# A change to a kernel

A Trainium2 kernel in raw Bass. Each change is traced through the code before it is run; then its result is given, and at the end why.

## The inputs

From the reference program:

~~~python
D_MODEL = 1024
BATCH = 1
SEQ = 128
DEPTH = 1
DEC_BATCH = 1
DEC_SEQ = 512
PAST_LEN = 256
GRID_W = 64
D_CONV = 512
CONV_K = 31
D_MLSTM = 512
N_HEADS = 4
HEAD_DIM = D_MLSTM // N_HEADS
CHUNK = 64
N_GROUPS = 4
EXPERTS_PER_GROUP = 4
N_EXPERTS = N_GROUPS * EXPERTS_PER_GROUP
TOP_K_IN_GROUP = 2
D_EXPERT = 256
N_ADA = 6
EPS = 1e-6
N_IN = 2 * D_CONV + 4 * D_MLSTM + 4 * N_HEADS + 2 * D_MODEL
kernel_name = 'hybrid_conv_mlstm_hmoe_diffusion_step'
_drawn_inputs = setup_inputs
def setup_inputs(seed: int = 0) -> dict:
    key = jax.random.key(seed)
    ks = jax.random.split(key, 32)
    nrm = lambda k, shape, s: jax.random.normal(k, shape, jnp.float32) * s
    D = D_MODEL
    f_bias = jnp.linspace(3.0, 6.0, N_HEADS, dtype=jnp.float32)
    gate_sel = jnp.array([0.0, 1.0], jnp.float32)[None, None, :, None]
    b_gates = nrm(ks[12], (DEPTH, 2, 2, N_HEADS), 0.1) + gate_sel * f_bias
    return {
        'x_prompt': nrm(ks[0], (BATCH, SEQ, D), 1.0),
        'x_sample': nrm(ks[1], (DEC_BATCH, DEC_SEQ, D), 1.0),
        'state_C': nrm(ks[2], (DEC_BATCH, DEPTH, 2, N_HEADS, HEAD_DIM, HEAD_DIM), 0.3),
        'state_n': nrm(ks[3], (DEC_BATCH, DEPTH, 2, N_HEADS, HEAD_DIM), 0.3),
        'state_m': nrm(ks[4], (DEC_BATCH, DEPTH, 2, N_HEADS), 0.5),
        'c': nrm(ks[5], (DEC_BATCH, D), 1.0),
        'c_ctx': nrm(ks[6], (D,), 1.0),
        'norm1_g': 1.0 + nrm(ks[7], (DEPTH, D), 0.05),
        'w_ada': nrm(ks[8], (DEPTH, D, N_ADA * D), 0.5 * D ** -0.5),
        'b_ada': nrm(ks[9], (DEPTH, N_ADA * D), 0.02),
        'w_in': nrm(ks[10], (DEPTH, D, N_IN), D ** -0.5),
        'b_in': nrm(ks[11], (DEPTH, N_IN), 0.02),
        'b_gates': b_gates,
        'w_dw': nrm(ks[13], (DEPTH, CONV_K, D_CONV), CONV_K ** -0.5),
        'b_dw': nrm(ks[14], (DEPTH, D_CONV), 0.02),
        'conv_ln_g': 1.0 + nrm(ks[15], (DEPTH, D_CONV), 0.05),
        'conv_ln_b': nrm(ks[16], (DEPTH, D_CONV), 0.02),
        'w_conv_out': nrm(ks[17], (DEPTH, D_CONV, D), D_CONV ** -0.5),
        'mlstm_hn_g': 1.0 + nrm(ks[18], (DEPTH, D_MLSTM), 0.05),
        'w_mlstm_out': nrm(ks[19], (DEPTH, D_MLSTM, D), D_MLSTM ** -0.5),
        'w_o': nrm(ks[20], (DEPTH, D, D), D ** -0.5),
        'norm2_g': 1.0 + nrm(ks[21], (DEPTH, D), 0.05),
        'w_rg': nrm(ks[22], (DEPTH, D, N_GROUPS), D ** -0.5),
        'b_rg': nrm(ks[23], (DEPTH, N_GROUPS), 0.01),
        'w_re': nrm(ks[24], (DEPTH, D, N_EXPERTS), D ** -0.5),
        'b_re': nrm(ks[25], (DEPTH, N_EXPERTS), 0.01),
        'w_e_gate': nrm(ks[26], (DEPTH, N_EXPERTS, D, D_EXPERT), D ** -0.5),
        'w_e_up': nrm(ks[27], (DEPTH, N_EXPERTS, D, D_EXPERT), D ** -0.5),
        'w_e_down': nrm(ks[28], (DEPTH, N_EXPERTS, D_EXPERT, D), D_EXPERT ** -0.5),
        'norm_final_g': 1.0 + nrm(ks[29], (D,), 0.05),
    }
def setup_inputs(seed=0):
    import zlib
    import numpy as np
    out = dict(_drawn_inputs(seed))
    spreads = {}
    factors = {'state_C': 8.0,
     'state_n': 8.0,
     'state_m': 8.0,
     'b_dw': 8.0,
     'conv_ln_g': 6.649,
     'conv_ln_b': 7.014,
     'mlstm_hn_g': 8.0,
     'norm2_g': 2.88,
     'b_rg': 8.0,
     'b_re': 7.197}
    for name, (base, spread) in spreads.items():
        noise = np.random.default_rng([zlib.crc32(name.encode()), seed]).standard_normal(out[name].shape)
        drawn = base * np.exp(spread * noise) if base else spread * noise
        out[name] = __import__('jax').numpy.asarray(drawn.astype(out[name].dtype))
    for name, factor in factors.items():
        out[name] = (out[name] * factor).astype(out[name].dtype)
    return out
~~~

## The kernel

This version passes the check below. Parts that the changes do not touch are left out, as marked.

~~~python
from contextlib import ExitStack
import concourse.bass as bass
from concourse import mybir
P = 128
D = 1024
KT = D // P
TP, TL = 128, 512
T = TP + TL
NT = T // P
HALF = T // 2
H, HD = 4, 128
DI = H * HD
# ... lines 13 to 21 left out
YW = UW - 2 * PADW
NE, GE, NG = 16, 4, 4
DE = 256
# ... lines 25 to 30 stand in the diff
QS = HD ** -0.5
NEG = -1e30
F32, F32R, BF16, I32 = mybir.dt.float32, mybir.dt.float32r, mybir.dt.bfloat16, mybir.dt.int32
ALU = mybir.AluOpType
ACT = mybir.ActivationFunctionType
AX = mybir.AxisListType.X
MUL, ADD, SUB, MAX, MIN = ALU.mult, ALU.add, ALU.subtract, ALU.max, ALU.min
# ... lines 38 to 44 left out
    def z(kind, n, with_ada=True):
# ... lines 46 to 55 left out
    for kind, n in (("v", 2), ("k", 2), ("q", 2), ("gma", 4), ("o", 2)):
# ... lines 57 to 65 left out
UNITS = units()
G0 = len(UNITS)
# ... lines 68 to 71 left out
    for kind, i in UNITS:
# ... lines 73 to 75 left out
        elif kind in ZKINDS:
# ... lines 77 to 87 left out
def build(nc, a, out):
    top = ExitStack()
    block_stack = ExitStack()
    def sem(name):
        return top.enter_context(nc.semaphore(name))
    def keep(name, shape, dt=F32):
# ... lines 94 to 100 stand in the diff
    onesb = keep("onesb", [P, P], BF16)
    mask = keep("mask", [P, 2, P], BF16)
# ... lines 103 to 113 left out
    rms = keep("rms", [P, 32])
    bqs = keep("bqs", [P, CT])
    lgs = keep("lgs", [P, CT])
    raw = keep("raw", [P, NRAW, CH])
    wh0 = keep("wh0", [P, 3, CH], F32R)
    wl0 = keep("wl0", [P, 3, CH], F32R)
    K = 1024
    spans = []
    def place(name, at, shape, dt=F32):
        with ExitStack() as s:
            if at:
                s.enter_context(nc.sbuf_tensor(f"gap_{name}", [P, int(at)], mybir.dt.uint8))
            t = s.enter_context(nc.sbuf_tensor(name, shape, dt))
        return t
# ... lines 128 to 136 left out
    CV0 = 100 * K + 256
# ... lines 138 to 173 left out
    sgb = place("sgb", 40 * K, [P, KT, T])
    hmt = place("hmt", VT0, [P, H, T])
    ml = place("ml", 40 * K, [P, KT, T], F32R)
    mh = place("mh", SG0, [P, KT, T], F32R)
    mrg = place("mrg", SM0, [P, 2, 2, T])
# ... lines 179 to 185 stand in the diff
    R0 = CV0 + 8 * K
    lg = place("lg", R0, [P, NT, 20])
    wr = place("wr", R0 + 512, [P, KT, 20])
    rb = place("rb", R0 + 1536, [P, 20])
    iota = place("iota", R0 + 2 * K, [P, P])
# ... lines 191 to 207 stand in the diff
    wl1 = place("wl1", 44 * K, [P, 3, CH], F32R)
    xh = place("xh", 68 * K, [P, 2, KT, P], F32R)
    xl = place("xl", 76 * K, [P, 2, KT, P], F32R)
    xg = place("xg", 84 * K, [P, 2, D])
# ... lines 212 to 226 stand in the diff
    flat = psum[:, :, :].rearrange("p b n -> p (b n)")
    x_in, vec_in, gw_in, late_in = sem("x_in"), sem("vec_in"), sem("gw_in"), sem("late_in")
    state_in = [sem(f"state_in{i}") for i in range(2)]
    raw_in = [sem(f"raw_in{i}") for i in range(NRAW)]
# ... lines 231 to 237 left out
    dve_step = sem("dve_step")
# ... lines 239 to 261 left out
        sem(n) for n in ("hn_inv", "hn_rstd", "hn_scaled", "hn_pe", "hmt_done"))
    o_done = sem("o_done")
    conv_step, ln_pe, ln_cent, ln_sq, ln_inv, ln_rstd, ln_norm, ln_y = (
        sem(n) for n in ("conv_step", "ln_pe", "ln_cent", "ln_sq", "ln_inv", "ln_rstd", "ln_norm", "ln_y"))
# ... lines 266 to 270 left out
    gb_pe, gb_free, gb_dve = sem("gb_pe"), sem("gb_free"), sem("gb_dve")
    bsc_done = sem("bsc_done")
    x2_in, x2_done = sem("x2_in"), sem("x2_done")
# ... lines 274 to 293 stand in the diff
             (V_LB, a["conv_ln_b"][0]), (V_HN, a["mlstm_hn_g"][0])]
    def wsrc(kind, i):
        if kind == "ada":
            return a["w_ada"][0, :, i * 256:(i + 1) * 256].rearrange("(k p) n -> p k n", p=P)
        if kind in WCOL:
            c = WCOL[kind] + i * 256
            return a["w_in"][0, :, c:c + 256].rearrange("(k p) n -> p k n", p=P)
        if kind in ("wc", "wm"):
# ... lines 302 to 312 left out
    def raw_owner(g):
        return (g - G0) % 3
    def raw_landed(eng, g):
        eng.wait_ge(raw_in[g % NRAW], 16 * (g // NRAW + 1))
    VEC_IN = 16 * (len(VROWS) + 1)
    GATE_IN = 16 * 8 + 32
    def chunk_used(eng, g):
        kind, i = UNITS[g]
        if TILES_OF[g]:
            eng.wait_ge(z_done, TILES_OF[g][-1][0] + 1)
        elif kind in ("wc", "wm"):
            eng.wait_ge(ab_done, 8 * (i + 1))
        else:
            eng.wait_ge(wo_done, NT * (i + 1))
    def split_matmuls(pe, dst, pairs):
        n = 3 * len(pairs)
        k = 0
        for lh, ll, rh, rl in pairs:
            for left, right in ((lh, rh), (lh, rl), (ll, rh)):
                mm = pe.matmul(dst, left, right, start=(k == 0), stop=(k == n - 1))
                k += 1
        return mm
    def load_mod(eng, j):
        if j >= 2:
            eng.wait_ge(gb_pe, 4 * (j - 1))
        eng.dma_start(mk[0:4, j % 2, :], mod_d[:, j * D:(j + 1) * D]).then_inc(gb_in[j % 2], 16)
# ... lines 339 to 345 stand in the diff
            act.wait_ge(h2_pe, 2 * t + q + 1)
            act.activation(h2t[:, t % 2, 4 * q:4 * q + 4, :],
                           psum[:, (2 * t + q) % 4, :].rearrange("p (k n) -> p k n", k=4), ACT.Copy).then_inc(h2_ev, 1)
    def routing(dve, then):
        four = lambda n: r1[:, n, 0:80].rearrange("p (t g e) -> p t g e", t=NT, g=NG)
        full = lambda n: r1[:, n, 0:80].rearrange("p (t e) -> p t e", t=NT)
        col = lambda n: r1[:, n, 0:NT]
        over = lambda ap, w: ap.unsqueeze(2).to_broadcast([P, NT, w])
# ... lines 354 to 367 left out
        then(dve.scalar_tensor_tensor(out=plane(10, GE), in0=plane(9, GE), scalar=NEG, in1=plane(7, GE), op0=MUL, op1=ADD))
# ... lines 369 to 382 left out
        pos, q, cnt, ov, incl, base, blk, s = full(2), full(6), r1[:, 7, 0:NE], r1[:, 8, 0:NE], r1[:, 9, 0:NE], r1[:, 10, 0:NE], full(11), full(12)
# ... lines 384 to 392 left out
        then(dve.scalar_tensor_tensor(out=base, in0=base, scalar=float(NE - 1), in1=iota[:, 0:NE], op0=ADD, op1=SUB))
# ... lines 394 to 398 left out
        then(dve.scalar_tensor_tensor(out=s, in0=q, scalar=-float(CAP), in1=pos, op0=MUL, op1=ADD))
        for i, hot in enumerate((13, 14)):
            then(dve.tensor_tensor(full(15), full(hot), blk, MUL))
            then(dve.tensor_reduce(col(16), full(15), AX, ADD))
            then(dve.tensor_tensor(full(15), full(hot), s, MUL))
            then(dve.tensor_reduce(col(17), full(15), AX, ADD))
            then(dve.scalar_tensor_tensor(out=col(18), in0=col(16), scalar=float(CAP), in1=col(17), op0=MUL, op1=ADD))
# ... lines 406 to 458 stand in the diff
        for t in range(NT):
            src = a["x_prompt"][0] if t == 0 else a["x_sample"][0, (t - 1) * P:t * P, :]
            sp.dma_start(x5[:, t, :], src).then_inc(x_in, 16)
        for g, (kind, i) in enumerate(UNITS):
            if g >= NRAW:
# ... lines 464 to 487 stand in the diff
        pool.memset(identb[:, :], 0.0).then_inc(consts, 1)
        pool.memset(ones[:, :], 1.0).then_inc(consts, 1)
# ... lines 490 to 517 left out
    def _(pe):
        def turn(dst, src, n=P):
            return pe.transpose(dst, src, ident[0:n, 0:n])
# ... lines 521 to 545 left out
        def gemm(tile, wh, wl, hook=None):
# ... lines 547 to 643 left out
        for g, (kind, i) in enumerate(UNITS):
# ... lines 645 to 684 left out
        for half in range(2):
# ... lines 686 to 688 left out
            for m in range(4):
                for br in range(2):
# ... lines 691 to 697 left out
                    for k in range(4):
                        cols = slice(k * 512 + m * P, k * 512 + (m + 1) * P)
# ... lines 700 to 716 left out
        for i in range(4):
            g = UNIT_AT["wo", i]
            pe.wait_ge(lo_done, g + 1)
            for t in range(NT):
                n = NT * i + t
                if n >= 4:
                    pe.wait_ge(wo_free, n - 3)
                elif n < 2:
                    pe.wait_ge(ab_free, 16)
                for k in range(KT):
# ... lines 727 to 729 left out
                    w_hi, w_lo = (w[:, g % 3, k * 256:(k + 1) * 256] for w in (wh0, wl0))
# ... lines 731 to 733 left out
                mm.then_inc(wo_done, 1)
        for t in range(NT):
            pe.wait_ge(h2_dve, t + 1)
            for q in range(2):
                n = 2 * t + q
                if n >= 4:
                    pe.wait_ge(h2_ev, n - 3)
# ... lines 741 to 747 stand in the diff
                pe.wait_ge(gb_free, 16)
            else:
                pe.wait_ge(lg_free, t)
            for k in range(KT):
                mm = pe.matmul(psum[:, 4, 0:20], h2t[:, t % 2, k, :], wr[:, k, :], start=(k == 0), stop=(k == KT - 1))
            mm.then_inc(lg_done, 1)
        pe.wait_ge(picked, 1)
        for t in range(NT):
            for s in range(t):
                pe.matmul(psum[:, 5, t * NE:(t + 1) * NE], onesb[:, :], picks[:, s, :], start=(s == 0), stop=False)
            pe.matmul(psum[:, 5, t * NE:(t + 1) * NE], upper[:, :], picks[:, t, :], start=(t == 0), stop=True)
        for t in range(NT):
            mm = pe.matmul(psum[:, 5, NT * NE:(NT + 1) * NE], onesb[:, :], picks[:, t, :], start=(t == 0),
                           stop=(t == NT - 1))
# ... lines 762 to 803 stand in the diff
                cols = lambda w, j: w[:, 2, j * D + q * 512:j * D + (q + 1) * 512]
# ... lines 805 to 810 stand in the diff
            raw_landed(act, g)
            if g >= 3:
                chunk_used(act, g - 3)
            act.activation(wh0[:, g % 3, :], raw[:, g % NRAW, :], ACT.Copy).then_inc(hi_done, 1)
# ... lines 815 to 988 left out
        for g, (kind, i) in enumerate(UNITS):
# ... lines 990 to 1006 left out
            if kind == "wc":
# ... lines 1008 to 1010 left out
                if i == 1:
# ... lines 1012 to 1016 left out
                    for t in range(NT):
                        src = a["x_prompt"][0] if t == 0 else a["x_sample"][0, (t - 1) * P:t * P, :]
                        act.dma_start(x2[:, t, :], src).then_inc(x2_in, 16)
                    act.dma_start(g2n[:, :], a["norm2_g"][0:1, :].to_broadcast([P, D])).then_inc(late_in, 16)
                    act.dma_start(gfb[:, :], a["norm_final_g"].rearrange("(o n) -> o n", o=1).to_broadcast([P, D])).then_inc(late_in, 16)
                    act.dma_start(wr[:, :, 0:NG], a["w_rg"][0].rearrange("(k p) n -> p k n", p=P)).then_inc(late_in, 16)
                    act.dma_start(wr[:, :, NG:20], a["w_re"][0].rearrange("(k p) n -> p k n", p=P)).then_inc(late_in, 16)
                    act.dma_start(rb[:, 0:NG], a["b_rg"][0:1, :].to_broadcast([P, NG])).then_inc(late_in, 16)
                    act.dma_start(rb[:, NG:20], a["b_re"][0:1, :].to_broadcast([P, NE])).then_inc(late_in, 16)
                raw_hi(g + 3)
            if (kind, i) == ("wm", 1):
                for j, dst in enumerate((bg1, bsh, bsc, bg2)):
                    for n in range(4):
                        act.wait_ge(gb_pe, 4 * j + n + 1)
                        act.activation(dst[:, n // 2, (n % 2) * 512:(n % 2 + 1) * 512], psum[:, 4 + n, :], ACT.Copy,
                                       bias=1.0 if j == 2 else 0.0).then_inc(gb_free, 1)
                    if j < 2:
                        load_mod(act, j + 2)
        for t in range(NT):
            act.wait_ge(x2_done, t + 1)
# ... lines 1037 to 1109 stand in the diff
    def _(dve):
        steps = [0]
        def then(ins):
            steps[0] += 1
            ins.then_inc(dve_step, 1)
            dve.wait_ge(dve_step, steps[0])
# ... lines 1116 to 1134 left out
        for d in range(2):
            for f in range(2):
                dst = slice(64 * f + 32 * d, 64 * f + 32 * d + H)
# ... lines 1138 to 1147 left out
        for k in range(KT):
            for v, cols in ((0, slice(0, TP)), (1, slice(TP, T))):
                ins = dve.tensor_scalar(xt[:, k, cols], xt[:, k, cols], sc1[:, k, v:v + 1], sh1[:, k, v:v + 1], MUL, ADD)
# ... lines 1151 to 1187 left out
        then(dve.scalar_tensor_tensor(out=gz[0:64, 1, :], in0=gz[0:64, 1, :], scalar=0.0, in1=gz[0:64, 2, :], op0=MIN,
                                      op1=SUB))
# ... lines 1190 to 1319 left out
        for v in range(2):
            then(dve.tensor_tensor(scol[:, v:v + 1], ident[0:5, v:v + 1], ident[0:5, v + 2:v + 3], ADD))
            then(dve.tensor_tensor(scol[:, v:v + 1], scol[:, v:v + 1], ident[0:5, 4:5], ADD))
            ins = dve.tensor_scalar(sel5[:, v, :], ones[0:5, :], scol[:, v:v + 1], None, MUL)
        ins.then_inc(gb_dve, 1)
        dve.wait_ge(gb_free, 12)
        dve.wait_ge(late_in, 16 * 6)
        for v in range(2):
            ins = dve.tensor_tensor(bsc[:, v, :], bsc[:, v, :], g2n[:, :], MUL)
        then(ins)
        then(dve.tensor_tensor_scan(iota[:, :], ones[:, :], ones[:, :], -1.0, MUL, ADD))
        then(dve.tensor_tensor(tmp[:, 0, 0:P], ident[:, :], iota[:, :], MUL))
# ... lines 1332 to 1411 stand in the diff
        "w_rg", "b_rg", "w_re", "b_re", "w_e_gate", "w_e_up", "w_e_down", "norm_final_g"]
_OUTS = [("y_prompt", (1, TP, D)), ("y_sample", (1, TL, D)), ("new_C", (1, 1, 2, H, HD, HD)), ("new_n", (1, 1, 2, H, HD)),
# ... lines 1414 to 1429 left out
~~~

## The check

Each version is built for the chip and then run in the instruction-level simulator with its race detector on. The run must end, and the outputs must be finite and agree with the reference within bounds. A version can fail by a data race, a semaphore race, a deadlock, NaN or inf, wrong values, a read of memory that it has not written, or a refusal by the build. The simulator fills memory that was never written with NaN and refuses most reads of bytes that still belong to an earlier tile.

## Change 1, to the kernel above

~~~diff
--- before.py
+++ after.py
@@ -25,6 +25,7 @@
 CAP = P
 OVER = 9
 NB = NE + OVER
+NS = NB + NB % 2
 CH = 2048
 NRAW = 3
 EPS = 1e-6
@@ -94,7 +95,7 @@
         return top.enter_context(nc.sbuf_tensor(name, shape, dt))
     mod_d = nc.dram_tensor("mod_d", [4, 4 * D], F32, kind="Internal").ap()
     h2_d = nc.dram_tensor("h2_d", [T, D], F32, kind="Internal").ap()
-    y_d = nc.dram_tensor("y_d", [NB * CAP, D], F32, kind="Internal").ap()
+    y_d = nc.dram_tensor("y_d", [NS * CAP, D], F32, kind="Internal").ap()
     ident = keep("ident", [P, P])
     identb = keep("identb", [P, P], BF16)
     ones = keep("ones", [P, P])
@@ -179,7 +180,7 @@
     x2 = place("x2", 0, [P, NT, D])
     mk = place("mk", 20 * K, [5, 2, D])
     g2n = place("g2n", 28 * K, [P, D])
-    tmp = place("tmp", 32 * K, [P, 2, D])
+    tmp = place("tmp", 126 * K, [P, 2, 256])
     bg1 = place("bg1", 60 * K, [P, 2, D])
     bsh = place("bsh", 68 * K, [P, 2, D])
     bsc = place("bsc", CV0, [P, 2, D])
@@ -191,17 +192,18 @@
     upper = place("upper", R0 + 2560, [P, P], BF16)
     wgt = place("wgt", R0 + 3 * K, [P, NT, 2])
     row_i = place("row_i", R0 + 3 * K + 64, [P, NT, 2], I32)
-    slot_i = place("slot_i", R0 + 3 * K + 128, [P, NB], I32)
-    over_i = place("over_i", R0 + 3 * K + 256, [P, OVER], I32)
+    slot_i = place("slot_i", R0 + 3 * K + 128, [P, NS], I32)
+    expert_i = place("expert_i", R0 + 4 * K + 640, [P, NS], I32)
+    pairs_i = place("pairs_i", R0 + 4 * K + 768, [P, 1], I32)
     sel5 = place("sel5", R0 + 3 * K + 320, [5, 2, P])
     h2t = place("h2t", 40 * K, [P, 2, KT, P])
     r1 = place("r1", 48 * K, [P, 20, NT * NE])
     oa = place("oa", 56 * K, [P, 2, NT, P], BF16)
-    ob = place("ob", 59 * K, [P, 2, NT, 2, NB], BF16)
-    obh = place("obh", 62 * K, [P, NT, NB])
-    orow = place("orow", 64 * K, [P, OVER, NE])
+    ob = place("ob", 59 * K, [P, 2, NT, 2, NS], BF16)
+    obh = place("obh", 62 * K, [P, NT, NS])
+    orow = place("orow", 64 * K, [P, NS - NE, NE])
     picks = place("picks", 65 * K, [P, NT, NE], BF16)
-    h2 = place("h2", 20 * K, [P, 2, D])
+    h2 = place("h2", 20 * K, [P, NT, D])
     scol = place("scol", R0 + 4 * K + 512, [5, 2])
     tokcol = place("tokcol", R0 + 4 * K + 576, [P, 1])
     wh1 = place("wh1", 20 * K, [P, 3, CH], F32R)
@@ -212,15 +214,17 @@
     yy = place("yy", 92 * K, [P, 2, D])
     sil = place("sil", CV0, [P, DE])
     act_ = place("act", CV0 + K, [P, DE])
+    slot_b = place("slot_b", CV0 + 4 * K, [P, 2], I32)
     ah = place("ah", CV0 + 2 * K, [P, 2, P], F32R)
     al = place("al", CV0 + 3 * K, [P, 2, P], F32R)
+    tick = place("tick", CV0 + 4 * K + 64, [P, 3], I32)
     bg2 = place("bg2", R0 + 5 * K, [P, 2, D])
     gfb = place("gfb", R0 + 13 * K, [P, D])
-    ya = place("ya", 20 * K, [P, 2, D])
-    yb = place("yb", 28 * K, [P, 2, D])
-    yo = place("yo", 36 * K, [P, 2, D])
-    fsq = place("fsq", 44 * K, [P, D])
-    hsqr = place("hsqr", 28 * K, [P, D])
+    ya = place("ya", 20 * K, [P, NT, D])
+    yb = place("yb", 40 * K, [P, NT, D])
+    yo = place("yo", 60 * K, [P, NT, D])
+    fsq = place("fsq", 84 * K, [P, D])
+    hsqr = place("hsqr", 76 * K, [P, D])
     plane = lambda n, w: r1[:, n, 0:NT * w].rearrange("p (t w) -> p t w", w=w)
     rexp = [plane(0, NG), plane(1, 1)]
     psum = top.enter_context(nc.psum_tensor("psum", [P, 8, 512], F32))
@@ -274,20 +278,21 @@
     wo_done, wo_free = sem("wo_done"), sem("wo_free")
     h2_ss, h2_inv, h2_rstd, h2_dve, h2_pe, h2_ev, lg_done, lg_free = (
         sem(n) for n in ("h2_ss", "h2_inv", "h2_rstd", "h2_dve", "h2_pe", "h2_ev", "lg_done", "lg_free"))
-    h2_st = [sem(f"h2_st{i}") for i in range(2)]
+    h2_st = sem("h2_st")
     rt_x, rt_exp, rt_pe = sem("rt_x"), sem("rt_exp"), sem("rt_pe")
     picked, hots, tables = sem("picked"), sem("hots"), sem("tables")
-    e_hi, e_lo_dve, e_lo_pool, e_used = sem("e_hi"), sem("e_lo_dve"), sem("e_lo_pool"), sem("e_used")
+    e_hi, e_lo, d_hi, d_lo, e_used = (sem(n) for n in ("e_hi", "e_lo", "d_hi", "d_lo", "e_used"))
+    slot_set = sem("slot_set")
     xg_in = [sem(f"xg_in{i}") for i in range(2)]
     xt_done, x_hi, x_lo = sem("xt_done"), sem("x_hi"), sem("x_lo")
     gu_done, sil_done, act_done, at_done, a_hi, a_lo, dn_done = (
         sem(n) for n in ("gu_done", "sil_done", "act_done", "at_done", "a_hi", "a_lo", "dn_done"))
     y_act, y_dve = sem("y_act"), sem("y_dve")
     y_st = [sem(f"y_st{i}") for i in range(2)]
-    yg_in = [sem(f"yg_in{i}") for i in range(2)]
-    f_scaled, f_taken, f_sum, f_ss, f_inv, f_rstd, f_out = (
-        sem(n) for n in ("f_scaled", "f_taken", "f_sum", "f_ss", "f_inv", "f_rstd", "f_out"))
-    f_st = [sem(f"f_st{i}") for i in range(2)]
+    yg_in = [sem(f"yg_in{i}") for i in range(NT)]
+    f_scaled, f_both, f_gated, f_sum, f_ss, f_inv, f_rstd, f_out = (
+        sem(n) for n in ("f_scaled", "f_both", "f_gated", "f_sum", "f_ss", "f_inv", "f_rstd", "f_out"))
+    f_st = sem("f_st")
     VROWS = [(V_CTX, a["c_ctx"]), (V_C, a["c"][0]), (V_G1, a["norm1_g"][0]),
              (V_BSH, a["b_ada"][0, 0:2 * D]), (V_BA, a["b_in"][0, C_A:C_Q]), (V_BQ, a["b_in"][0, C_Q:C_IF]),
              (V_BMA, a["b_in"][0, C_MA:C_MB + D]), (V_BDW, a["b_dw"][0]), (V_LG, a["conv_ln_g"][0]),
@@ -339,7 +344,7 @@
         eng.dma_start(mk[4:5, j % 2, :], a["b_ada"][0:1, (j + 2) * D:(j + 3) * D]).then_inc(gb_in[j % 2], 16)
     def h2_out(act, t):
         act.wait_ge(h2_dve, t + 1)
-        act.dma_start(h2_d[t * P:(t + 1) * P, :], h2[:, t % 2, :]).then_inc(h2_st[t % 2], 16)
+        act.dma_start(h2_d[t * P:(t + 1) * P, :], h2[:, t, :]).then_inc(h2_st, 16)
         if t >= 2:
             act.wait_ge(lg_done, t - 1)
         for q in range(2):
@@ -406,53 +411,71 @@
             then(dve.tensor_copy(row_i[:, :, i], col(18)))
             then(dve.tensor_tensor(oa[:, i, :, :], iota[:, :].unsqueeze(1).to_broadcast([P, NT, P]), over(col(17), P),
                                    ALU.is_equal))
-            then(dve.tensor_tensor(obh[:, :, :], iota[:, 0:NB].unsqueeze(1).to_broadcast([P, NT, NB]), over(col(16), NB),
+            then(dve.tensor_tensor(obh[:, :, :], iota[:, 0:NS].unsqueeze(1).to_broadcast([P, NT, NS]), over(col(16), NS),
                                    ALU.is_equal))
             then(dve.tensor_scalar(ob[:, i, :, 0, :], obh[:, :, :], tokcol[:, :], None, MUL))
-            ins = dve.tensor_tensor(ob[:, i, :, 1, :], obh[:, :, :], over(iota[:, 0:NT], NB), MUL)
+            ins = dve.tensor_tensor(ob[:, i, :, 1, :], obh[:, :, :], over(iota[:, 0:NT], NS), MUL)
             if i == 0:
                 then(ins)
         ins.then_inc(hots, 1)
-        eo = obh[:, :, :].rearrange("p t n -> p (t n)")
         dve.wait_ge(hots, 1)
-        big = orow[:, :, :]
-        then(dve.tensor_tensor(big, iota[:, 0:OVER].unsqueeze(2).to_broadcast([P, OVER, NE]),
-                               incl.unsqueeze(1).to_broadcast([P, OVER, NE]), ALU.is_ge))
-        then(dve.tensor_reduce(r1[:, 17, 0:OVER], big, AX, ADD))
-        then(dve.tensor_scalar(r1[:, 17, 0:OVER], r1[:, 17, 0:OVER], float(NE - 1), None, MIN))
-        then(dve.tensor_copy(over_i[:, :], r1[:, 17, 0:OVER]))
+        over_e = r1[:, 17, 0:NS - NE]
+        then(dve.tensor_tensor(orow[:, :, :], iota[:, 0:NS - NE].unsqueeze(2).to_broadcast([P, NS - NE, NE]),
+                               incl.unsqueeze(1).to_broadcast([P, NS - NE, NE]), ALU.is_ge))
+        then(dve.tensor_reduce(over_e, orow[:, :, :], AX, ADD))
+        then(dve.tensor_scalar(over_e, over_e, float(NE - 1), None, MIN))
+        dve.tensor_copy(expert_i[:, 0:NE], iota[:, 0:NE])
+        dve.tensor_copy(expert_i[:, NE:NS], over_e)
+        odds, pairs = r1[:, 18, 0:(NS - NE) // 2], r1[:, 18, 8:9]
+        then(dve.tensor_scalar(odds, iota[:, 0:NS - NE:2], incl[:, NE - 1:NE], None, ALU.is_lt))
+        then(dve.tensor_reduce(pairs, odds, AX, ADD))
+        dve.tensor_copy(pairs_i[:, :], pairs)
         dve.wait_ge(rt_pe, 2)
-        then(dve.tensor_copy(r1[:, 16, 0:2 * NB], psum[:, 6, 0:2 * NB]))
-        then(dve.scalar_tensor_tensor(out=r1[:, 17, 0:NB], in0=r1[:, 16, NB:2 * NB], scalar=float(P), in1=r1[:, 16, 0:NB],
+        then(dve.tensor_copy(r1[:, 16, 0:2 * NS], psum[:, 6, 0:2 * NS]))
+        then(dve.scalar_tensor_tensor(out=r1[:, 17, 0:NS], in0=r1[:, 16, NS:2 * NS], scalar=float(P), in1=r1[:, 16, 0:NS],
                                       op0=MUL, op1=ADD))
-        dve.tensor_copy(slot_i[:, :], r1[:, 17, 0:NB]).then_inc(tables, 1)
+        dve.tensor_copy(slot_i[:, :], r1[:, 17, 0:NS]).then_inc(tables, 1)
+    def pair_count(eng):
+        eng.wait_ge(tables, 1)
+        return eng.value_load(pairs_i[0:1, 0:1], min_val=0, max_val=(NS - NE) // 2) + NE // 2
+    def over_pairs(eng, pairs, body):
+        body(0, True, False)
+        with eng.Fori(1, pairs - 1) as j:
+            body(j, False, False)
+        body(pairs - 1, False, True)
     def experts_pool(pool):
-        pool.wait_ge(h2_st[0], 16 * 3)
-        pool.wait_ge(h2_st[1], 16 * 2)
-        pool.wait_ge(tables, 1)
-        for b in range(NB + 1):
-            if b < NB:
-                if b >= 2:
-                    pool.wait_ge(xt_done, 2 * (b - 1))
-                else:
-                    pool.wait_ge(wo_done, 4 * NT)
-                pool.indirect_dma_start(out=xg[:, b % 2, :], out_offset=None, in_=h2_d,
-                                        in_offset=bass.IndirectOffsetOnAxis(ap=slot_i[:, b:b + 1], axis=0),
-                                        bounds_check=T - 1).then_inc(xg_in[b % 2], 16)
-            if b >= 1:
-                pool.wait_ge(e_hi, 3 * b)
-                n = b - 1
-                pool.tensor_tensor((wl0, wl1)[n % 2][:, 2, :], raw[:, (G0 + 3 * n + 2) % NRAW, :],
-                                   (wh0, wh1)[n % 2][:, 2, :].bitcast(F32), SUB).then_inc(e_lo_pool, 1)
+        pool.wait_ge(h2_st, 16 * NT)
+        pairs = pair_count(pool)
+        def carry(n, ap):
+            pool.tensor_tensor(tick[:, n:n + 1], ap, ap, ADD)
+        def gather(j, s, count):
+            pool.tensor_copy(slot_b[:, s:s + 1], slot_i[:, bass.ds(count, 1)]).then_inc(slot_set, 1)
+            pool.wait_ge(slot_set, count + 1)
+            carry(0, slot_b[:, s:s + 1])
+            pool.indirect_dma_start(out=xg[:, s, :], out_offset=None, in_=h2_d,
+                                    in_offset=bass.IndirectOffsetOnAxis(ap=slot_b[:, s:s + 1], axis=0),
+                                    bounds_check=T - 1).then_inc(xg_in[s], 16)
+        def body(j, first, last):
+            for s in range(2):
+                b = 2 * j + s
+                if not last:
+                    pool.wait_ge(xt_done, 2 * b + 2)
+                    carry(1, slot_b[:, s:s + 1])
+                    gather(j + 1, s, b + 2)
+                pool.wait_ge(d_hi, b + 1)
+                pool.tensor_tensor((wl0, wl1)[s][:, 2, :], raw[:, (G0 + 2) % NRAW, :],
+                                   (wh0, wh1)[s][:, 2, :].bitcast(F32), SUB).then_inc(d_lo, 1)
+        gather(0, 0, 0)
+        gather(0, 1, 1)
+        over_pairs(pool, pairs, body)
         for i in range(2):
-            pool.wait_ge(y_st[i], 16 * (-(-(NB - i) // 2)))
+            pool.wait_ge(y_st[i], 16 * pairs)
+        carry(2, row_i[:, 0, 0:1])
         for t in range(NT):
-            if t >= 2:
-                pool.wait_ge(f_taken, t - 1)
             for i, buf in enumerate((ya, yb)):
-                pool.indirect_dma_start(out=buf[:, t % 2, :], out_offset=None, in_=y_d,
+                pool.indirect_dma_start(out=buf[:, t, :], out_offset=None, in_=y_d,
                                         in_offset=bass.IndirectOffsetOnAxis(ap=row_i[:, t, i:i + 1], axis=0),
-                                        bounds_check=NB * CAP - 1).then_inc(yg_in[t % 2], 16)
+                                        bounds_check=NS * CAP - 1).then_inc(yg_in[t], 16)
     block = top.enter_context(nc.Block())
     @block.sync
     def _(sp):
@@ -464,24 +487,24 @@
                 sp.wait_ge(lo_done, g - NRAW + 1)
             src = wsrc(kind, i)
             sp.dma_start(chunk(raw, g % NRAW, src.shape[1]), src).then_inc(raw_in[g % NRAW], 16)
-        for b in range(NB):
-            if b >= NE:
-                if b == NE:
-                    sp.wait_ge(tables, 1)
-                e = sp.value_load(over_i[0:1, b - NE:b - NE + 1], min_val=0, max_val=NE - 1)
-                pick = lambda w: w[0, bass.ds(e, 1), :, :].rearrange("a (k p) n -> p (a k) n", p=P)
-            else:
-                pick = lambda w: w[0, b, :, :].rearrange("(k p) n -> p k n", p=P)
+        def block_weights(b, pick):
             for c, name in enumerate(("w_e_gate", "w_e_up", "w_e_down")):
-                g = G0 + 3 * b + c
-                if b == 0:
+                g = G0 + c
+                if isinstance(b, int) and b == 0:
                     sp.wait_ge(lo_done, g - NRAW + 1)
-                elif raw_owner(g) == 2:
-                    sp.wait_ge(e_lo_pool, b)
+                elif c == 2:
+                    sp.wait_ge(d_lo, b)
                 else:
-                    sp.wait_ge(e_lo_dve, 2 * (b - 1) + c + 1)
+                    sp.wait_ge(e_lo, 2 * b + c - 1)
                 src = pick(a[name])
                 sp.dma_start(chunk(raw, g % NRAW, src.shape[1]), src).then_inc(raw_in[g % NRAW], 16)
+        for b in range(2):
+            block_weights(b, lambda w: w[0, b, :, :].rearrange("(k p) n -> p k n", p=P))
+        pairs = pair_count(sp)
+        with sp.Fori(1, pairs) as j:
+            for s in range(2):
+                e = sp.value_load(expert_i[0:1, bass.ds(2 * j + s, 1)], min_val=0, max_val=NE - 1)
+                block_weights(2 * j + s, lambda w: w[0, bass.ds(e, 1), :, :].rearrange("a (k p) n -> p (a k) n", p=P))
     @block.gpsimd
     def _(pool):
         pool.memset(ident[:, :], 0.0).then_inc(consts, 1)
@@ -741,7 +764,7 @@
                 elif n == 0:
                     pe.wait_ge(wo_free, 4 * NT)
                 for k in range(4):
-                    mm = turn(psum[:, n % 4, k * P:(k + 1) * P], h2[:, t % 2, (4 * q + k) * P:(4 * q + k + 1) * P])
+                    mm = turn(psum[:, n % 4, k * P:(k + 1) * P], h2[:, t, (4 * q + k) * P:(4 * q + k + 1) * P])
                 mm.then_inc(h2_pe, 1)
             pe.wait_ge(h2_ev, 2 * t + 2)
             if t == 0:
@@ -762,42 +785,29 @@
         mm.then_inc(rt_pe, 1)
         pe.wait_ge(hots, 1)
         for n in range(2 * NT):
-            mm = pe.matmul(psum[:, 6, 0:2 * NB], oa[:, n // NT, n % NT, :], ob[:, n // NT, n % NT, :, :],
+            mm = pe.matmul(psum[:, 6, 0:2 * NS], oa[:, n // NT, n % NT, :], ob[:, n // NT, n % NT, :, :],
                            start=(n == 0), stop=(n == 2 * NT - 1))
         mm.then_inc(rt_pe, 1)
-        def turn_rows(b, q):
-            if q == 0:
-                pe.wait_ge(xg_in[b % 2], 16 * (b // 2 + 1))
-            if b:
-                pe.wait_ge(x_lo, 2 * (b - 1) + q + 1)
-            for k in range(4):
-                mm = turn(psum[:, 2 + q, k * P:(k + 1) * P], xg[:, b % 2, (4 * q + k) * P:(4 * q + k + 1) * P])
-            mm.then_inc(xt_done, 1)
-        pe.wait_ge(h2_ev, 2 * NT)
-        pe.wait_ge(gb_free, 16)
-        turn_rows(0, 0)
-        turn_rows(0, 1)
-        for b in range(NB):
-            wh, wl = (wh0, wh1)[b % 2], (wl0, wl1)[b % 2]
-            pe.wait_ge(e_lo_dve, 2 * (b + 1))
-            pe.wait_ge(x_lo, 2 * (b + 1))
-            if b >= 2:
-                pe.wait_ge(act_done, b - 1)
-            both = lambda w, k: w[:, 0:2, k * DE:(k + 1) * DE]
-            pairs = [(xh[:, b % 2, k, :], xl[:, b % 2, k, :], both(wh, k), both(wl, k)) for k in range(KT)]
-            split_matmuls(pe, psum[:, b % 2, :], pairs).then_inc(gu_done, 1)
-            if b + 1 < NB:
-                turn_rows(b + 1, 0)
+        def turn_x(j, s, b):
+            pe.wait_ge(xg_in[s], 16 * j + 16)
+            for q in range(2):
+                if not (isinstance(b, int) and b == 0):
+                    pe.wait_ge(x_lo, 2 * b + q - 1)
+                for k in range(4):
+                    mm = turn(psum[:, 2 + q, k * P:(k + 1) * P], xg[:, s, (4 * q + k) * P:(4 * q + k + 1) * P])
+                mm.then_inc(xt_done, 1)
+        def turn_act(b, first=False):
             pe.wait_ge(act_done, b + 1)
-            if b:
+            if not first:
                 pe.wait_ge(a_lo, b)
-            turn(psum[:, 4, 0:P], act_[:, 0:P])
-            turn(psum[:, 4, P:2 * P], act_[:, P:2 * P]).then_inc(at_done, 1)
-            if b + 1 < NB:
-                turn_rows(b + 1, 1)
+            for j in range(2):
+                mm = turn(psum[:, 4, j * P:(j + 1) * P], act_[:, j * P:(j + 1) * P])
+            mm.then_inc(at_done, 1)
+        def down(s, b, first=False):
+            wh, wl = (wh0, wh1)[s], (wl0, wl1)[s]
             pe.wait_ge(a_lo, b + 1)
-            pe.wait_ge(e_lo_pool, b + 1)
-            if b:
+            pe.wait_ge(d_lo, b + 1)
+            if not first:
                 pe.wait_ge(y_act, b)
                 pe.wait_ge(y_dve, b)
             for q in range(2):
@@ -805,6 +815,29 @@
                 mm = split_matmuls(pe, psum[:, 5 + q, :],
                                    [(ah[:, j, :], al[:, j, :], cols(wh, j), cols(wl, j)) for j in range(2)])
             mm.then_inc(e_used, 1)
+        pe.wait_ge(h2_ev, 2 * NT)
+        pe.wait_ge(gb_free, 16)
+        turn_x(0, 0, 0)
+        pairs = pair_count(pe)
+        def body(j, first, last):
+            for s in range(2):
+                b = 2 * j + s
+                start = first and s == 0
+                if not start:
+                    turn_act(b - 1, first and s == 1)
+                if not (last and s == 1):
+                    turn_x(j + s, 1 - s, b + 1)
+                wh, wl = (wh0, wh1)[s], (wl0, wl1)[s]
+                pe.wait_ge(e_lo, 2 * b + 2)
+                pe.wait_ge(x_lo, 2 * b + 2)
+                both = lambda w, k: w[:, 0:2, k * DE:(k + 1) * DE]
+                split_matmuls(pe, psum[:, s, :], [(xh[:, s, k, :], xl[:, s, k, :], both(wh, k), both(wl, k))
+                                                  for k in range(KT)]).then_inc(gu_done, 1)
+                if not start:
+                    down(1 - s, b - 1, first and s == 1)
+        over_pairs(pe, pairs, body)
+        turn_act(2 * pairs - 1)
+        down(1, 2 * pairs - 1)
     @block.scalar
     def _(act):
         def raw_hi(g):
@@ -1037,73 +1070,88 @@
             act.activation(hsqr[:, :], x2[:, t, :], ACT.Square, accum_out=rms[:, 16 + t:17 + t]).then_inc(h2_ss, 1)
             act.wait_ge(h2_inv, t + 1)
             act.activation(rms[:, 24 + t:25 + t], rms[:, 24 + t:25 + t], ACT.Sqrt).then_inc(h2_rstd, 1)
-            if t:
-                h2_out(act, t - 1)
-        h2_out(act, NT - 1)
+        for t in range(NT):
+            h2_out(act, t)
         for n in range(2):
             act.wait_ge(rt_x, n + 1)
             src = rexp[n]
             act.activation(src, src, ACT.Exp).then_inc(rt_exp, 1)
-        def w_hi(b, c):
-            g = G0 + 3 * b + c
-            raw_landed(act, g)
-            if b >= 2:
+        def w_hi(s, j, b, c, first=False):
+            g = G0 + c
+            act.wait_ge(raw_in[g % NRAW], 16 * (g // NRAW + 1) + 16 * b)
+            if not first and c < 2:
+                act.wait_ge(gu_done, b - 1)
+            elif not first:
                 act.wait_ge(e_used, b - 1)
-            elif b == 1:
-                act.wait_ge(tables, 1)
-            else:
-                act.wait_ge(wo_done, 4 * NT)
-            act.activation((wh0, wh1)[b % 2][:, c, :], raw[:, g % NRAW, :], ACT.Copy).then_inc(e_hi, 1)
-        def x_high(b, q):
+            act.activation((wh0, wh1)[s][:, c, :], raw[:, g % NRAW, :], ACT.Copy).then_inc(d_hi if c == 2 else e_hi, 1)
+        def x_high(s, b, q, first=False):
             act.wait_ge(xt_done, 2 * b + q + 1)
-            if b >= 2:
+            if not first:
                 act.wait_ge(gu_done, b - 1)
-            act.activation(xh[:, b % 2, 4 * q:4 * q + 4, :], psum[:, 2 + q, :].rearrange("p (k n) -> p k n", k=4),
+            act.activation(xh[:, s, 4 * q:4 * q + 4, :], psum[:, 2 + q, :].rearrange("p (k n) -> p k n", k=4),
                            ACT.Copy).then_inc(x_hi, 1)
-        def store_y(b):
+        def a_high(b, first=False):
+            act.wait_ge(at_done, b + 1)
+            if not first:
+                act.wait_ge(e_used, b)
+            act.activation(ah[:, :, :], psum[:, 4, 0:DE].rearrange("p (j n) -> p j n", j=2), ACT.Copy).then_inc(a_hi, 1)
+        def y_left(s, j, b, first=False):
+            act.wait_ge(e_used, b + 1)
+            if not first:
+                act.wait_ge(y_st[s], 16 * j)
+            act.activation(yy[:, s, 0:512], psum[:, 5, :], ACT.Copy).then_inc(y_act, 1)
+        def store_y(s, b):
             act.wait_ge(y_act, b + 1)
             act.wait_ge(y_dve, b + 1)
-            act.dma_start(y_d[b * CAP:(b + 1) * CAP, :], yy[:, b % 2, :]).then_inc(y_st[b % 2], 16)
+            act.dma_start(y_d[bass.ds(b * CAP, CAP), :], yy[:, s, :]).then_inc(y_st[s], 16)
+        act.wait_ge(wo_done, 4 * NT)
         for c in range(3):
-            w_hi(0, c)
-        x_high(0, 0)
-        x_high(0, 1)
-        for b in range(NB):
-            if b + 1 < NB:
-                w_hi(b + 1, 0)
-                w_hi(b + 1, 1)
-            act.wait_ge(gu_done, b + 1)
-            if b:
-                act.wait_ge(act_done, b)
-            act.activation(sil[:, :], psum[:, b % 2, 0:DE], ACT.Silu).then_inc(sil_done, 1)
-            if b:
-                store_y(b - 1)
-            if b + 1 < NB:
-                x_high(b + 1, 0)
-            act.wait_ge(at_done, b + 1)
-            if b:
-                act.wait_ge(e_used, b)
-            act.activation(ah[:, :, :], psum[:, 4, 0:DE].rearrange("p (j n) -> p j n", j=2), ACT.Copy).then_inc(a_hi, 1)
-            if b + 1 < NB:
-                x_high(b + 1, 1)
-                w_hi(b + 1, 2)
-            act.wait_ge(e_used, b + 1)
-            if b >= 2:
-                act.wait_ge(y_st[b % 2], 16 * (b // 2))
-            act.activation(yy[:, b % 2, 0:512], psum[:, 5, :], ACT.Copy).then_inc(y_act, 1)
-        store_y(NB - 1)
+            w_hi(0, 0, 0, c, True)
+        for q in range(2):
+            x_high(0, 0, q, True)
+        pairs = pair_count(act)
+        def body(j, first, last):
+            for s in range(2):
+                b = 2 * j + s
+                start = first and s == 0
+                if not start:
+                    a_high(b - 1, first)
+                if not (last and s == 1):
+                    for q in range(2):
+                        x_high(1 - s, b + 1, q, start)
+                if not first:
+                    store_y(s, b - 2)
+                if not start:
+                    w_hi(s, j, b, 2, first)
+                if not (last and s == 1):
+                    for c in range(2):
+                        w_hi(1 - s, j + s, b + 1, c, start)
+                act.wait_ge(gu_done, b + 1)
+                if not start:
+                    act.wait_ge(act_done, b)
+                act.activation(sil[:, :], psum[:, s, 0:DE], ACT.Silu).then_inc(sil_done, 1)
+                if not start:
+                    y_left(1 - s, j if s else j - 1, b - 1, first)
+        over_pairs(act, pairs, body)
+        a_high(2 * pairs - 1)
+        store_y(0, 2 * pairs - 2)
+        y_left(1, pairs - 1, 2 * pairs - 1)
+        store_y(1, 2 * pairs - 1)
+        for t in range(NT + 1):
+            if t < NT:
+                act.wait_ge(yg_in[t], 32)
+                act.activation(ya[:, t, :], ya[:, t, :], ACT.Copy, scale=wgt[:, t, 0:1]).then_inc(f_scaled, 1)
+            if t:
+                n = t - 1
+                act.wait_ge(f_sum, n + 1)
+                act.activation(fsq[:, :], yo[:, n, :], ACT.Square, accum_out=rms[:, n:n + 1]).then_inc(f_ss, 1)
+                act.wait_ge(f_inv, n + 1)
+                act.activation(rms[:, 8 + n:9 + n], rms[:, 8 + n:9 + n], ACT.Sqrt).then_inc(f_rstd, 1)
         for t in range(NT):
-            act.wait_ge(yg_in[t % 2], 32 * (t // 2 + 1))
-            act.activation(ya[:, t % 2, :], ya[:, t % 2, :], ACT.Copy, scale=wgt[:, t, 0:1]).then_inc(f_scaled, 1)
-            act.wait_ge(f_sum, t + 1)
-            act.activation(fsq[:, :], yo[:, t % 2, :], ACT.Square, accum_out=rms[:, t:t + 1]).then_inc(f_ss, 1)
-            act.wait_ge(f_inv, t + 1)
-            act.activation(rms[:, 8 + t:9 + t], rms[:, 8 + t:9 + t], ACT.Sqrt).then_inc(f_rstd, 1)
             act.wait_ge(f_out, t + 1)
             dst = out["y_prompt"][0] if t == 0 else out["y_sample"][0, (t - 1) * P:t * P, :]
-            act.dma_start(dst, yo[:, t % 2, :]).then_inc(f_st[t % 2], 16)
-        act.wait_ge(f_st[0], 16 * 3)
-        act.wait_ge(f_st[1], 16 * 2)
+            act.dma_start(dst, yo[:, t, :]).then_inc(f_st, 16)
+        act.wait_ge(f_st, 16 * NT)
         act.wait_ge(cout_st, 32 * len(CHAINS))
         act.wait_ge(m_st, 32)
     @block.vector
@@ -1332,80 +1380,96 @@
         then(dve.tensor_reduce(tokcol[:, :], tmp[:, 0, 0:P], AX, ADD))
         then(dve.tensor_scalar(upper[:, :], iota[:, :], tokcol[:, :], None, ALU.is_gt))
         dve.wait_ge(x2_in, 16 * NT)
-        for n in range(4 * NT):
+        def add_mixed(n):
             i, t = n // NT, n % NT
             v, cols = min(t, 1), slice(i * 256, (i + 1) * 256)
             dve.wait_ge(wo_done, n + 1)
-            dve.tensor_tensor(tmp[:, n % 2, 0:256], psum[:, n % 4, 0:256], bg1[:, v, cols], MUL).then_inc(wo_free, 1)
+            dve.tensor_tensor(tmp[:, n % 2, :], psum[:, n % 4, 0:256], bg1[:, v, cols], MUL).then_inc(wo_free, 1)
             dve.wait_ge(wo_free, n + 1)
-            ins = dve.tensor_tensor(x2[:, t, cols], x2[:, t, cols], tmp[:, n % 2, 0:256], ADD)
-            if i == 3:
-                ins.then_inc(x2_done, 1)
+            ins = dve.tensor_tensor(x2[:, t, cols], x2[:, t, cols], tmp[:, n % 2, :], ADD)
+            ins.then_inc(x2_done if i == 3 else dve_step, 1)
+            if i < 3:
+                steps[0] += 1
+        for n in range(3 * NT):
+            add_mixed(n)
+        for t in range(NT + 1):
+            if t < NT:
+                add_mixed(3 * NT + t)
+            if t:
+                m = t - 1
+                v = min(m, 1)
+                dve.wait_ge(h2_ss, m + 1)
+                then(dve.tensor_scalar(rms[:, 24 + m:25 + m], rms[:, 16 + m:17 + m], 1.0 / D, EPS, MUL, ADD))
+                dve.reciprocal(rms[:, 24 + m:25 + m], rms[:, 24 + m:25 + m]).then_inc(h2_inv, 1)
+                dve.wait_ge(h2_rstd, m + 1)
+                then(dve.scalar_tensor_tensor(out=h2[:, m, :], in0=x2[:, m, :], scalar=rms[:, 24 + m:25 + m],
+                                              in1=bsc[:, v, :], op0=MUL, op1=MUL))
+                dve.tensor_tensor(h2[:, m, :], h2[:, m, :], bsh[:, v, :], ADD).then_inc(h2_dve, 1)
+        for t in range(NT):
+            dve.wait_ge(lg_done, t + 1)
+            dve.tensor_tensor(lg[:, t, :], psum[:, 4, 0:20], rb[:, :], ADD).then_inc(lg_free, 1)
+        routing(dve, then)
+        def w_lo(s, b, c):
+            g = G0 + c
+            dve.wait_ge(e_hi, 2 * b + c + 1)
+            dve.tensor_tensor((wl0, wl1)[s][:, c, :], raw[:, g % NRAW, :], (wh0, wh1)[s][:, c, :].bitcast(F32),
+                              SUB).then_inc(e_lo, 1)
+        def x_low(s, b, q):
+            dve.wait_ge(x_hi, 2 * b + q + 1)
+            dve.tensor_tensor(xl[:, s, 4 * q:4 * q + 4, :], psum[:, 2 + q, :].rearrange("p (k n) -> p k n", k=4),
+                              xh[:, s, 4 * q:4 * q + 4, :].bitcast(F32), SUB).then_inc(x_lo, 1)
+        def a_low(b):
+            dve.wait_ge(a_hi, b + 1)
+            dve.tensor_tensor(al[:, :, :], psum[:, 4, 0:DE].rearrange("p (j n) -> p j n", j=2), ah[:, :, :].bitcast(F32),
+                              SUB).then_inc(a_lo, 1)
+        def y_right(s, j, b, first=False):
+            dve.wait_ge(e_used, b + 1)
+            if not first:
+                dve.wait_ge(y_st[s], 16 * j)
+            dve.tensor_copy(yy[:, s, 512:D], psum[:, 6, :]).then_inc(y_dve, 1)
+        w_lo(0, 0, 0)
+        w_lo(0, 0, 1)
+        x_low(0, 0, 0)
+        x_low(0, 0, 1)
+        pairs = pair_count(dve)
+        def body(j, first, last):
+            for s in range(2):
+                b = 2 * j + s
+                start = first and s == 0
+                if not start:
+                    a_low(b - 1)
+                if not (last and s == 1):
+                    for q in range(2):
+                        x_low(1 - s, b + 1, q)
+                    for c in range(2):
+                        w_lo(1 - s, b + 1, c)
+                dve.wait_ge(sil_done, b + 1)
+                if not start:
+                    dve.wait_ge(at_done, b)
+                dve.tensor_tensor(act_[:, :], psum[:, s, DE:2 * DE], sil[:, :], MUL).then_inc(act_done, 1)
+                if not start:
+                    y_right(1 - s, j if s else j - 1, b - 1, first)
+        over_pairs(dve, pairs, body)
+        a_low(2 * pairs - 1)
+        y_right(1, pairs - 1, 2 * pairs - 1)
         for t in range(NT + 1):
             if t < NT:
                 v = min(t, 1)
-                dve.wait_ge(h2_ss, t + 1)
-                then(dve.tensor_scalar(rms[:, 24 + t:25 + t], rms[:, 16 + t:17 + t], 1.0 / D, EPS, MUL, ADD))
-                dve.reciprocal(rms[:, 24 + t:25 + t], rms[:, 24 + t:25 + t]).then_inc(h2_inv, 1)
-                dve.wait_ge(h2_rstd, t + 1)
-                if t >= 2:
-                    dve.wait_ge(h2_st[t % 2], 16 * (t // 2))
-                    dve.wait_ge(h2_pe, 2 * (t - 1))
-                then(dve.scalar_tensor_tensor(out=h2[:, t % 2, :], in0=x2[:, t, :], scalar=rms[:, 24 + t:25 + t],
-                                              in1=bsc[:, v, :], op0=MUL, op1=MUL))
-                dve.tensor_tensor(h2[:, t % 2, :], h2[:, t % 2, :], bsh[:, v, :], ADD).then_inc(h2_dve, 1)
+                dve.wait_ge(f_scaled, t + 1)
+                dve.scalar_tensor_tensor(out=yo[:, t, :], in0=yb[:, t, :], scalar=wgt[:, t, 1:2], in1=ya[:, t, :],
+                                         op0=MUL, op1=ADD).then_inc(f_both, 1)
+                dve.wait_ge(f_both, t + 1)
+                dve.tensor_tensor(yo[:, t, :], yo[:, t, :], bg2[:, v, :], MUL).then_inc(f_gated, 1)
+                dve.wait_ge(f_gated, t + 1)
+                dve.tensor_tensor(yo[:, t, :], yo[:, t, :], x2[:, t, :], ADD).then_inc(f_sum, 1)
             if t:
-                dve.wait_ge(lg_done, t)
-                dve.tensor_tensor(lg[:, t - 1, :], psum[:, 4, 0:20], rb[:, :], ADD).then_inc(lg_free, 1)
-        routing(dve, then)
-        def w_lo(b, c):
-            g = G0 + 3 * b + c
-            dve.wait_ge(e_hi, 3 * b + c + 1)
-            dve.tensor_tensor((wl0, wl1)[b % 2][:, c, :], raw[:, g % NRAW, :], (wh0, wh1)[b % 2][:, c, :].bitcast(F32),
-                              SUB).then_inc(e_lo_dve, 1)
-        def x_low(b, q):
-            dve.wait_ge(x_hi, 2 * b + q + 1)
-            dve.tensor_tensor(xl[:, b % 2, 4 * q:4 * q + 4, :], psum[:, 2 + q, :].rearrange("p (k n) -> p k n", k=4),
-                              xh[:, b % 2, 4 * q:4 * q + 4, :].bitcast(F32), SUB).then_inc(x_lo, 1)
-        w_lo(0, 0)
-        w_lo(0, 1)
-        x_low(0, 0)
-        x_low(0, 1)
-        for b in range(NB):
-            if b + 1 < NB:
-                w_lo(b + 1, 0)
-                w_lo(b + 1, 1)
-            dve.wait_ge(sil_done, b + 1)
-            if b:
-                dve.wait_ge(at_done, b)
-            dve.tensor_tensor(act_[:, :], psum[:, b % 2, DE:2 * DE], sil[:, :], MUL).then_inc(act_done, 1)
-            if b + 1 < NB:
-                x_low(b + 1, 0)
-            dve.wait_ge(a_hi, b + 1)
-            dve.tensor_tensor(al[:, :, :], psum[:, 4, 0:DE].rearrange("p (j n) -> p j n", j=2), ah[:, :, :].bitcast(F32),
-                              SUB).then_inc(a_lo, 1)
-            if b + 1 < NB:
-                x_low(b + 1, 1)
-            dve.wait_ge(e_used, b + 1)
-            if b >= 2:
-                dve.wait_ge(y_st[b % 2], 16 * (b // 2))
-            dve.tensor_copy(yy[:, b % 2, 512:D], psum[:, 6, :]).then_inc(y_dve, 1)
-        for t in range(NT):
-            v = min(t, 1)
-            dve.wait_ge(f_scaled, t + 1)
-            if t >= 2:
-                dve.wait_ge(f_st[t % 2], 16 * (t // 2))
-            dve.scalar_tensor_tensor(out=yo[:, t % 2, :], in0=yb[:, t % 2, :], scalar=wgt[:, t, 1:2], in1=ya[:, t % 2, :],
-                                     op0=MUL, op1=ADD).then_inc(f_taken, 1)
-            dve.wait_ge(f_taken, t + 1)
-            then(dve.tensor_tensor(yo[:, t % 2, :], yo[:, t % 2, :], bg2[:, v, :], MUL))
-            dve.tensor_tensor(yo[:, t % 2, :], yo[:, t % 2, :], x2[:, t, :], ADD).then_inc(f_sum, 1)
-            dve.wait_ge(f_ss, t + 1)
-            then(dve.tensor_scalar(rms[:, 8 + t:9 + t], rms[:, t:t + 1], 1.0 / D, EPS, MUL, ADD))
-            dve.reciprocal(rms[:, 8 + t:9 + t], rms[:, 8 + t:9 + t]).then_inc(f_inv, 1)
-            dve.wait_ge(f_rstd, t + 1)
-            dve.scalar_tensor_tensor(out=yo[:, t % 2, :], in0=yo[:, t % 2, :], scalar=rms[:, 8 + t:9 + t], in1=gfb[:, :],
-                                     op0=MUL, op1=MUL).then_inc(f_out, 1)
+                n = t - 1
+                dve.wait_ge(f_ss, n + 1)
+                then(dve.tensor_scalar(rms[:, 8 + n:9 + n], rms[:, n:n + 1], 1.0 / D, EPS, MUL, ADD))
+                dve.reciprocal(rms[:, 8 + n:9 + n], rms[:, 8 + n:9 + n]).then_inc(f_inv, 1)
+                dve.wait_ge(f_rstd, n + 1)
+                dve.scalar_tensor_tensor(out=yo[:, n, :], in0=yo[:, n, :], scalar=rms[:, 8 + n:9 + n], in1=gfb[:, :],
+                                         op0=MUL, op1=MUL).then_inc(f_out, 1)
     top.close()
 _INS = ["x_prompt", "x_sample", "state_C", "state_n", "state_m", "c", "c_ctx", "norm1_g", "w_ada", "b_ada", "w_in", "b_in",
         "b_gates", "w_dw", "b_dw", "conv_ln_g", "conv_ln_b", "w_conv_out", "mlstm_hn_g", "w_mlstm_out", "w_o", "norm2_g",
~~~

### Trace

1. Hunks in order.
- `NS = 26`; `y_d` grows to 26·128 rows.
- `tmp` moves to 126K as [P,2,256].
- New `expert_i`, `pairs_i`, `slot_b`, `tick`; `slot_i`, `ob`, `obh`, `orow` widen; `h2`, `ya`, `yb`, `yo` hold five tiles; `fsq`, `hsqr` move.
- Semaphores: single `h2_st` and `f_st`, five `yg_in`, new `e_lo`, `d_hi`, `d_lo`, `slot_set`, `f_both`, `f_gated`.
- `h2_out` stores `h2[:, t]`.
- `routing` writes `expert_i`, `pairs_i`; `pair_count`, `over_pairs` with `Fori`; Pool gathers through `slot_b`.
- SP loads blocks 0 and 1 statically, the rest in a `Fori`.
- PE (banks 0 to 6), ACT and DVE expert loops are rewritten in pairs; the h2 and final phases are re-pipelined.

2. Placement, in bytes from R0 = 108K+256.
- `slot_i` covers 3K+128 to 3K+232, below `sel5` at 3K+320, which ends at 4K+320.
- `expert_i` covers 4K+640 to 4K+744, `pairs_i` sits at 4K+768, `bg2` starts at 5K.
- `gfb` ends at absolute 125K+256, below `tmp` (126K to 128K).
- `ob` is 1040 bytes, `obh` 520, `orow` 640; each ends before its neighbour.
- `hsqr` (76K to 80K) starts where `bsh` ends. Does it overlap `mh`, which the `wo` matmuls may still read? `SG0` is left out, as are other tenants of 126K.
- `slot_b` and `tick` lie inside `bsc`. Pool writes them after `tables`, which DVE raises after its last `bsc` read. `tick` is only written.

3. The h2 phase. `h2` now spans 20K to 40K, over `mk`, `g2n` and the old `tmp`. `g2n` is read under `then(ins)` earlier on DVE; `mk` lies under tiles 0 and 1, which are written after `h2_rstd`, hence after `wo_done` 16. Each tile has its own slot, so the removed `h2_st` and `h2_pe` waits guarded a reuse that is gone. DVE runs `add_mixed(15)`, `add_mixed(16)`, then waits `h2_ss` 1; ACT needs only `x2_done` 1. `wo_free` reaches 20 without PE transposes. PE's `lg_free >= t` comes from the later `lg` loop, which needs `lg_done` t, already raised. `dve_step` gains 15 increments and `steps[0]` gains 15. Five stores share `h2_st`, and the only wait is the full 80.

4. The pair count. `incl[:, 15]` is read as the total of overflow blocks, since `over_e` counts `incl` entries against the block index; its writer is left out. `odds` compares 0, 2, 4, 6, 8 with it: total 0 gives 0, total 3 gives 2, total 9 gives 5. So `pairs` is 8 to 13 and 2·pairs covers every used block. `odds` is `r1[18, 0:5]`, `pairs` is `r1[18, 8]`, disjoint. The copies into `expert_i` and `pairs_i` carry no increment, but their sources come from `then` steps, and two more `then` steps precede `tables`. `over_e` is overwritten only after the `then` on the bank 6 copy. A padding block has slot index 0, a valid row of `h2_d`, and its expert is clamped to 15.

5. Pool. `gather` counts run 0, 1, 2, …, and `slot_set >= count + 1` matches its own copy. The rewrite of `slot_b[s]` and `xg[s]` for block b+2 follows `xt_done >= 2b+2`, and that transpose waited on `xg_in[s]`. The removed `wo_done` wait is implied by `tables`. PE's `turn_x(j+s, 1-s, b+1)`: b=0 waits `xg_in[1]` 16; b=1 waits `xg_in[0]` 32; b=4 waits `xg_in[1]` 48, the third gather into slot 1. The last trip gathers nothing, and PE skips only block 2·pairs. `carry` is an int32 add in SBUF, which the Trainium skill, "GPSIMD Engine Reference", describes as an exact add on that engine.

6. Weights. Raw slot `(G0+c) % 3` takes one load per block, so `16*(g//3+1) + 16*b` equals the old count. SP reloads after `e_lo >= 2b+c-1` (b=1, c=0: 1, which is `w_lo(0,0,0)`) or `d_lo >= b`; those reads follow `e_hi` or `d_hi`, so ACT's read is covered too. `wh[s][c<2]` for block b waits `gu_done >= b-1`, the matmuls of block b-2; `c=2` waits `e_used >= b-1`. The `wl` writes inherit both through `e_hi` and `d_hi`. `wh1` lies over `h2` and `h2t`: its first write follows `x_high(0,0,q)`, whose `xt_done` descends from Pool's `h2_st` wait, and follows `tables`. These reuses close.

7. PSUM. The Trainium skill, "PSUM — Partial Sum Buffer", forbids two engines on one bank and quadrant at once, reads included.
- Bank s: the removed `act_done >= b-1` is replaced by `turn_act(b-1)` waiting `act_done >= b`. DVE reads after `sil_done`.
- Banks 2 and 3: block b+1 waits `x_lo >= 2b+q+1`, the `x_low` of block b, itself after `x_hi`.
- Bank 4: `turn_act(b)` waits `a_lo >= b`; block 0 follows `act_done` 1, long after `lg_free`.
- Banks 5 and 6: `down(0)` follows PE's `tables` wait; later ones wait `y_act`, `y_dve >= b`.

8. Progress, trip b=2. PE needs `act_done` 2 (DVE trip 1), `a_lo` 1, `xg_in[1]` 32 (Pool trip 1), `x_lo` 6 and `e_lo` 6 (DVE trip 1). `down(1)` needs `a_lo` 2 from the head of DVE trip 2, after `a_high(1)`, which needs `at_done` 2 and `e_used` 1. It also needs `d_lo` 2, after `d_hi` 2 in ACT trip 1, and `y_act` 1 from the end of ACT trip 1. ACT trip 2 waits `gu_done` 2, `y_dve` 1, `e_used` 1, all from trip 1, and the raw load gated by `d_lo` 2. Every wait points at an earlier trip or an earlier line, so no cycle forms.

9. Stores. Trips 2 to 2p-1 store blocks 0 to 2p-3, the tail stores two more: 16·p on each `y_st`, matching Pool's wait. `y_left` for block 2j waits `y_st[0] >= 16j`, the store of block 2j-2; block 2j-1 waits `y_st[1] >= 16(j-1)`, zero at j=1. The next store on a slot is issued only after that wait, so one DMA is in flight per semaphore.

10. Final phase. `ya` and `yb` overwrite `wh1` and `wl1` after the last `y_st`, which follows the last `e_used`. `yo` (60K to 80K) is written after `f_scaled`, later still. `yg_in[t]` is waited at its full 32. `f_both` and `f_gated` order the in-place steps. Are unwritten rows read? With fewer than 13 pairs the tail of `y_d` stays unwritten, but `row_i` names only blocks below 16 plus the overflow total, all stored. Whether the whole `in_=y_d` counts as read, the Trainium skill does not say.

11. New forms: `value_load` on PE, ACT, DVE and Pool, `Fori`, waits on register expressions, `bass.ds` on a Pool operand. The Trainium skill does not say whether any is refused; the printed lines show no illegal engine or memory.

12. Weighing. No printed line gives a certain fault. Possible ones, by order met: a refusal of the register forms, an overlap of `hsqr` or `tmp` with an omitted tenant, the partly written `y_d`. The riskiest printed access is the final gather from `y_d`, closed by `pool.wait_ge(y_st[i], 16 * pairs)` and the count in step 4. The version is expected to pass.

Verdict before the run: it passes the check (chance of passing: 52 in 100).

### Result

The version failed with a data race.

~~~text
RaceCondition: Single-core race (core 0)
WRITE(slot_b) without proper synchronization with prior op READ(slot_b) which is Pool instruction #81, but this WRITE is only synchronized with Pool instructions through #78.
Prior Instruction I-406 :  PL TensorTensor wait:S[xt_done]>=2 out=[dt.int32@tick_set+1:[[3, 128], [1, 1]]] in=[dt.int32@slot_b_set:[[2, 128], [1, 1]], dt.int32@slot_b_set:[[2, 128], [1, 1]]] op=AluOpType.add 
Current Instruction I-407 :  PL TensorCopy out=[dt.int32@slot_b_set:[[2, 128], [1, 1]]] in=[dt.int32@slot_i_set+2:[[26, 128], [1, 1]]]  update:S[slot_set]++1
~~~

## Why change 1 failed

Another version passed the same check. Against the failing version:

~~~diff
--- before.py
+++ after.py
@@ -282,7 +282,7 @@
     rt_x, rt_exp, rt_pe = sem("rt_x"), sem("rt_exp"), sem("rt_pe")
     picked, hots, tables = sem("picked"), sem("hots"), sem("tables")
     e_hi, e_lo, d_hi, d_lo, e_used = (sem(n) for n in ("e_hi", "e_lo", "d_hi", "d_lo", "e_used"))
-    slot_set = sem("slot_set")
+    slot_set, y_filled = sem("slot_set"), sem("y_filled")
     xg_in = [sem(f"xg_in{i}") for i in range(2)]
     xt_done, x_hi, x_lo = sem("xt_done"), sem("x_hi"), sem("x_lo")
     gu_done, sil_done, act_done, at_done, a_hi, a_lo, dn_done = (
@@ -345,6 +345,8 @@
     def h2_out(act, t):
         act.wait_ge(h2_dve, t + 1)
         act.dma_start(h2_d[t * P:(t + 1) * P, :], h2[:, t, :]).then_inc(h2_st, 16)
+        for n in range(t, NS - NE, NT):
+            act.dma_start(y_d[(NE + n) * CAP:(NE + n + 1) * CAP, :], h2[:, t, :]).then_inc(y_filled, 16)
         if t >= 2:
             act.wait_ge(lg_done, t - 1)
         for q in range(2):
@@ -460,7 +462,7 @@
                 b = 2 * j + s
                 if not last:
                     pool.wait_ge(xt_done, 2 * b + 2)
-                    carry(1, slot_b[:, s:s + 1])
+                    carry(1, slot_i[:, 0:1])
                     gather(j + 1, s, b + 2)
                 pool.wait_ge(d_hi, b + 1)
                 pool.tensor_tensor((wl0, wl1)[s][:, 2, :], raw[:, (G0 + 2) % NRAW, :],
@@ -1109,6 +1111,8 @@
             w_hi(0, 0, 0, c, True)
         for q in range(2):
             x_high(0, 0, q, True)
+        act.wait_ge(h2_st, 16 * NT)
+        act.wait_ge(y_filled, 16 * (NS - NE))
         pairs = pair_count(act)
         def body(j, first, last):
             for s in range(2):
~~~

In Pool's `body`, `carry(1, slot_b[:, s:s + 1])` reads `slot_b` (I-406, waiting on `xt_done >= 2`: trip j=0, s=0). `gather` then opens with `pool.tensor_copy(slot_b[:, s:s + 1], slot_i[:, bass.ds(count, 1)])` (I-407, source `slot_i_set+2`, so count = b+2 = 2), which overwrites the same column. The add increments nothing and the copy has no wait of its own. `xt_done` orders only the earlier gather and transposes, not this read. The deciding rule comes from the message: a write on Pool must be synchronized with an earlier Pool read of the same bytes, and program order does not count. The passing kernel had no `slot_b`; it indexed `slot_i` directly.

The repair `carry(1, slot_i[:, 0:1])` points the read at a tile that is not rewritten in the loop, so the conflicting pair is gone: a cure for this pair. `carry(0, slot_b[:, s:s + 1])` stays; `wait_ge(slot_set, count + 1)` in the next `gather` likely orders it (message: "synchronized … through #78").

Only the checker objects: the add's result lands in `tick`, which no printed line reads. The Trainium skill, "GPSIMD Engine Reference", warns that consecutive Pool instructions are no barrier, but describes harm only for partitions written by a different core, which is narrower than the message's rule.

The trace in hindsight. Step 5 went wrong. It said "The rewrite of `slot_b[s]` and `xg[s]` for block b+2 follows `xt_done >= 2b+2`", and checked `carry` only as a legal operation ("an int32 add in SBUF"). It assumed that the gather DMA was the last reader of `slot_b[s]`. The printed lines show `carry(1, slot_b[:, s:s + 1])` standing after that wait, with no `then_inc`, directly before the copy into the same column. Listing the readers of `slot_b` would have given the race on the first trip. Step 2 noted "`tick` is only written" without looking at the input side.

Step 12 was therefore false in saying "No printed line gives a certain fault". The semaphore counts in steps 3 and 5 to 9 recount correctly. Step 10's doubt about the partly written `y_d` was not reached by the failing run; the passing version differs from it there too, and whether it would have failed is not run.

To carry over. When a change adds a dummy or wait-carrying instruction, check its inputs against the next write on the same engine: a Pool read with no increment, followed directly by a Pool write of the same bytes, is reported as a race even when the value read is unused.
